# A change to a kernel

A Trainium2 kernel in Tile. Each change is traced through the code before it is run; then its result is given, and at the end why.

## The inputs

From the reference program:

~~~python
D_MODEL = 1024
BATCH = 1
SEQ = 512
DEPTH = 2
DEC_BATCH = 8
DEC_SEQ = 16
PAST_LEN = 128
CHUNK = 64
N_MIXERS = 2
N_A = (DEPTH + 1) // 2
N_B = DEPTH // 2
EPS = 1e-5
EXPAND = 2
D_INNER = EXPAND * D_MODEL
SSM_HEAD_DIM = 64
SSM_HEADS = D_INNER // SSM_HEAD_DIM
SSM_STATE = 128
SSM_GROUPS = 8
HEADS_PER_GROUP = SSM_HEADS // SSM_GROUPS
GN = SSM_GROUPS * SSM_STATE
CONV_WIDTH = 4
CONV_DIM = D_INNER + 2 * GN
SSD_CHUNK = CHUNK
A_PROJ = D_INNER + CONV_DIM + SSM_HEADS
NORM_GROUP = D_INNER // SSM_GROUPS
G_WIDTH = EXPAND * D_MODEL
G_CHUNK = 128
G_GROUPS = 8
G_GROUP_DIM = G_WIDTH // G_GROUPS
B_PROJ = 3 * G_WIDTH
kernel_name = 'hybrid_ssd_gmlp_streaming_step'
_drawn_inputs = setup_inputs
def setup_inputs(seed: int = 0) -> dict:
    key = jax.random.key(seed)
    ks = jax.random.split(key, 20)
    f32 = jnp.float32
    def nrm(k, shape, scale):
        return scale * jax.random.normal(k, shape, f32)
    x_prompt = nrm(ks[0], (BATCH, SEQ, D_MODEL), 1.0)
    x_sample = nrm(ks[1], (DEC_BATCH, DEC_SEQ, D_MODEL), 1.0)
    cache_conv = nrm(ks[2], (N_A, DEC_BATCH, CONV_WIDTH - 1, CONV_DIM), 1.0)
    state_ssm = nrm(ks[3], (N_A, DEC_BATCH, SSM_HEADS, SSM_HEAD_DIM, SSM_STATE), 0.1)
    norm_w = 1.0 + nrm(ks[4], (DEPTH, D_MODEL), 0.1)
    final_norm_w = 1.0 + nrm(ks[5], (D_MODEL,), 0.1)
    a_w_in = nrm(ks[6], (N_A, D_MODEL, A_PROJ), D_MODEL ** -0.5)
    a_conv_w = nrm(ks[7], (N_A, CONV_WIDTH, CONV_DIM), CONV_WIDTH ** -0.5)
    a_conv_b = nrm(ks[8], (N_A, CONV_DIM), 0.02)
    dt0 = jnp.exp(jax.random.uniform(ks[9], (N_A, SSM_HEADS), f32, math.log(1e-3), math.log(1e-1)))
    a_dt_bias = dt0 + jnp.log(-jnp.expm1(-dt0))
    a_log = jnp.log(jax.random.uniform(ks[10], (N_A, SSM_HEADS), f32, 1.0, 16.0))
    a_d = 1.0 + nrm(ks[11], (N_A, SSM_HEADS), 0.1)
    a_norm_w = 1.0 + nrm(ks[12], (N_A, D_INNER), 0.1)
    a_w_out = nrm(ks[13], (N_A, D_INNER, D_MODEL), D_INNER ** -0.5)
    b_w_in = nrm(ks[14], (N_B, D_MODEL, B_PROJ), D_MODEL ** -0.5)
    b_ln_w = 1.0 + nrm(ks[15], (N_B, G_WIDTH), 0.1)
    b_ln_b = nrm(ks[16], (N_B, G_WIDTH), 0.02)
    b_w_sp = nrm(ks[17], (N_B, G_GROUPS, G_CHUNK, G_CHUNK), G_CHUNK ** -0.5)
    b_b_sp = 1.0 + nrm(ks[18], (N_B, G_GROUPS, G_CHUNK), 0.1)
    b_w_out = nrm(ks[19], (N_B, G_WIDTH, D_MODEL), G_WIDTH ** -0.5)
    return {'x_prompt': x_prompt, 'x_sample': x_sample,
            'cache_conv': cache_conv, 'state_ssm': state_ssm,
            'norm_w': norm_w, 'final_norm_w': final_norm_w,
            'a_w_in': a_w_in, 'a_conv_w': a_conv_w, 'a_conv_b': a_conv_b,
            'a_dt_bias': a_dt_bias, 'a_log': a_log, 'a_d': a_d,
            'a_norm_w': a_norm_w, 'a_w_out': a_w_out,
            'b_w_in': b_w_in, 'b_ln_w': b_ln_w, 'b_ln_b': b_ln_b,
            'b_w_sp': b_w_sp, 'b_b_sp': b_b_sp, 'b_w_out': b_w_out}
def setup_inputs(seed=0):
    import zlib
    import numpy as np
    out = dict(_drawn_inputs(seed))
    spreads = {}
    factors = {'b_ln_b': 2.911}
    for name, (base, spread) in spreads.items():
        noise = np.random.default_rng([zlib.crc32(name.encode()), seed]).standard_normal(out[name].shape)
        drawn = base * np.exp(spread * noise) if base else spread * noise
        out[name] = __import__('jax').numpy.asarray(drawn.astype(out[name].dtype))
    for name, factor in factors.items():
        out[name] = (out[name] * factor).astype(out[name].dtype)
    return out
~~~

## The kernel

This version passes the check below.

~~~python
from collections import deque
from contextlib import ExitStack
import concourse.bass as bass
import concourse.tile as tile
from concourse import mybir
from concourse._compat import with_exitstack
F32 = mybir.dt.float32
F32R = mybir.dt.float32r
I32 = mybir.dt.int32
AF = mybir.ActivationFunctionType
ALU = mybir.AluOpType
PSUM = bass.MemoryType.PSUM
P = 128
D = 1024
NT = 640
TT = 5
KD = D // P
HEADS = 32
GROUPS = 8
EPS = 1e-5
STEP = (-2 ** (-13 / 27), 2 ** (-4 / 9), -2 ** (-1 / 3))
SEED = 0x5EF9B8AF - 2 ** 31
HALVES = ((0, 384), (384, 640))
_C = {}
_off = 0
for _n, _w in (("nw0", 8), ("ident", 128), ("dtb", 32), ("alog", 32), ("sel", 32), ("blk", 8),
               ("triP", 128), ("triS", 128), ("sufP", 128), ("sufS", 128),
               ("convw", 128), ("convb", 32), ("dskip", 16), ("anw", 16), ("lnw", 16), ("lnb", 16)):
    _C[_n] = (_off, _off + _w)
    _off += _w
NCST = _off
NCST1 = _C["triP"][0]
@with_exitstack
def hybrid_step(ctx: ExitStack, tc: tile.TileContext, xin, xT0, cst, wdt, cache, wA, wAo, h0in, wB, wBv, wBo,
                lnwb, spc, bsp, nwb, y_out, nconv_out, sspP_out, sspS_out, v_out):
    nc = tc.nc
    V, S, G, T = nc.vector, nc.scalar, nc.gpsimd, nc.tensor
    const = ctx.enter_context(tc.tile_pool(name="const", bufs=1))
    wpool = ctx.enter_context(tc.tile_pool(name="wpool", bufs=3))
    npool = ctx.enter_context(tc.tile_pool(name="npool", bufs=1))
    small = ctx.enter_context(tc.tile_pool(name="small", bufs=4))
    ps_in = ctx.enter_context(tc.tile_pool(name="ps_in", bufs=2, space=PSUM))
    ps_m = ctx.enter_context(tc.tile_pool(name="ps_m", bufs=2, space=PSUM))
    ps_y = ctx.enter_context(tc.tile_pool(name="ps_y", bufs=2, space=PSUM))
    ps_op = ctx.enter_context(tc.tile_pool(name="ps_op", bufs=2, space=PSUM))
    h1 = const.tile([P, TT, D], F32, name="h1")
    csb = const.tile([P, NCST], F32, name="csb")
    ones = const.tile([P, P], F32, name="ones")
    V.memset(ones, 1.0)
    S.activation(small.tile([P, 1], F32, name="pre"), ones[:, 0:1], AF.Exp)
    def C(n):
        a, b = _C[n]
        return csb[:, a:b]
    ident, triP, triS = C("ident"), C("triP"), C("triS")
    def mm(out, lhsT, rhs, start=True, stop=True):
        T.matmul(out, lhsT=lhsT, rhs=rhs, start=start, stop=stop)
    def rsqrt(src, eps, n, src2=None):
        x = small.tile([P, n], F32, name="rx", tag="rx")
        r = small.tile([P, n], F32, name="rr", tag="rr")
        t = small.tile([P, n], F32, name="rt", tag="rt")
        if src2 is None:
            V.tensor_scalar(x, src, eps, None, ALU.add)
        else:
            V.scalar_tensor_tensor(x, src, eps, src2, ALU.add, ALU.add)
        V.tensor_scalar(r.bitcast(I32), x.bitcast(I32), 1, None, ALU.logical_shift_right)
        V.tensor_scalar(r.bitcast(I32), r.bitcast(I32), -1.0, float(0x5F3759DF if n > 1 else SEED), ALU.mult, ALU.add)
        for k in range(3):
            if n > 1:
                V.tensor_tensor(out=t, in0=r, in1=r, op=ALU.mult)
                V.scalar_tensor_tensor(t, t, -0.5, x, ALU.mult, ALU.mult)
                V.scalar_tensor_tensor(r, t, 1.5, r, ALU.add, ALU.mult)
            else:
                V.scalar_tensor_tensor(t, r, r, x, ALU.mult, ALU.mult)
                V.scalar_tensor_tensor(r, t, -3 * STEP[k] ** 2, r, ALU.add, ALU.mult)
        return r
    def wsplit(eng, pool, src, scale=None):
        raw = (pool or wpool).tile([P, 1024], F32, name="raw", tag="raw", bufs=2)
        nc.sync.dma_start(out=raw, in_=src)
        H = wpool.tile([P, 1024], F32R, name="wh", tag="wh", bufs=4)
        L = wpool.tile([P, 1024], F32R, name="wl", tag="wl", bufs=4)
        if scale is None:
            S.copy(out=H, in_=raw)
            eng.tensor_tensor(out=L, in0=raw, in1=H.bitcast(F32), op=ALU.subtract)
        else:
            S.activation(H, raw, AF.Identity, scale=scale)
            V.scalar_tensor_tensor(L, raw, scale, H.bitcast(F32), ALU.mult, ALU.subtract)
        return H, L
    class Stream:
        def __init__(self, srcs, ahead):
            self.srcs, self.ahead, self.got, self.n, self.pools = srcs, ahead, [], 0, {}
        def fill(self, ahead):
            while len(self.got) < min(len(self.srcs), self.n + ahead):
                i = len(self.got)
                self.got.append(wsplit(G if i in on_pool else V, self.pools.get(i), *self.srcs[i]))
        def first(self, n, between):
            raw = wpool.tile([P, 1024], F32, name="raw", tag="raw", bufs=2)
            H = wpool.tile([P, 1024], F32R, name="wh", tag="wh", bufs=4)
            L = wpool.tile([P, 1024], F32R, name="wl", tag="wl", bufs=4)
            for i in range(n):
                sl = slice(i * 1024 // n, (i + 1) * 1024 // n)
                nc.sync.dma_start(out=raw[:, sl], in_=self.srcs[0][0][:, sl])
                between(i)
                S.copy(out=H[:, sl], in_=raw[:, sl])
                V.tensor_tensor(out=L[:, sl], in0=raw[:, sl], in1=H[:, sl].bitcast(F32), op=ALU.subtract)
            self.got.append(None)
            self.n = 1
            return H, L
        def next(self, ahead=None):
            self.fill(1 + (self.ahead if ahead is None else ahead))
            r = self.got[self.n]
            self.got[self.n] = None
            self.n += 1
            return r
    def norm_tiles():
        xH = npool.tile([P, KD, NT], F32R, name="xH", tag="xH")
        xL = npool.tile([P, KD, NT], F32R, name="xL", tag="xL")
        return xH, xL
    def norm_first(zp, rb):
        xH, xL = norm_tiles()
        xt = zp.tile([P, KD, NT], F32, name="xt")
        nc.sync.dma_start(out=csb[:, :8], in_=cst[:, :8])
        nc.sync.dma_start(out=xt[:, 0, :], in_=xT0[0])
        dw = zp.tile([P, KD, HEADS], F32, name="dw")
        nc.sync.dma_start(out=dw, in_=wdt)
        dHL = zp.tile([P, KD, 2, HEADS], F32R, name="dHL")
        S.copy(out=dHL[:, :, 0], in_=dw)
        V.tensor_tensor(out=dHL[:, :, 1], in0=dw, in1=dHL[:, :, 0].bitcast(F32), op=ALU.subtract)
        W = stream.first(2, lambda i: [nc.sync.dma_start(out=xt[:, k, :], in_=xT0[k]) for k in ((1,), range(2, KD))[i]])
        nc.sync.dma_start(out=csb[:, 8:NCST1], in_=cst[:, 8:NCST1])
        acc = [zp.tile([P, NT], F32, name=f"sqa{i}") for i in range(2)]
        for k in range(KD):
            w = C("nw0")[:, k:k + 1]
            S.activation(xH[:, k, :], xt[:, k, :], AF.Identity, scale=w)
            V.scalar_tensor_tensor(xL[:, k, :], xt[:, k, :], w, xH[:, k, :].bitcast(F32), ALU.mult, ALU.subtract)
        stream.fill(1)
        warm = ps_op.tile([P, 512], F32, name="warm", tag="op")
        for _ in range(13):
            mm(warm[:, :P], ones, ones)
        pdt, px0 = [[pool.tile([P, 512], F32, name="pin", tag=tag)[:, :b - a] for a, b in HALVES]
                    for pool, tag in ((ps_y, "y"), (ps_in, "in"))]
        def dt_step(k):
            lw = dHL[:, k].rearrange("p a h -> p (a h)")
            for (a, b), o in zip(HALVES, pdt):
                mm(o[:64], lw, xH[:, k, a:b], start=(k == 0), stop=False)
                mm(o[:64], lw, xL[:, k, a:b], start=False, stop=(k == KD - 1))
        dt_step(0)
        for k in range(KD):
            if k + 1 < KD:
                dt_step(k + 1)
            for h in range(2):
                in_proj_step(W, (xH, xL), px0[h], h, k)
        dtT = zp.tile([64, NT], F32, name="dtT")
        for (a, b), o in zip(HALVES, pdt):
            S.copy(out=dtT[:, a:b], in_=o[:64])
        for k in range(KD):
            if k < 2:
                S.activation(acc[k], xt[:, k, :], AF.Square, scale=1.0 / 32)
            else:
                S.activation(xt[:, k, :], xt[:, k, :], AF.Square, scale=1.0 / 32)
                (V if k % 2 else G).tensor_tensor(out=acc[k % 2], in0=acc[k % 2], in1=xt[:, k, :], op=ALU.add)
        V.tensor_tensor(out=acc[0], in0=acc[0], in1=acc[1], op=ALU.add)
        rs = small.tile([P, TT], F32, name="rs0")
        def fin():
            pms = ps_m.tile([P, TT], F32, name="pms", tag="m")
            for t in range(TT):
                mm(pms[:, t:t + 1], acc[0][:, t * P:(t + 1) * P], ones[:, 0:1])
            V.tensor_copy(rs, rsqrt(pms, EPS, TT))
            ptd = ps_m.tile([P, TT, HEADS], F32, name="ptd", tag="m")
            for t in range(TT):
                mm(ptd[:, t, :], dtT[:, t * P:(t + 1) * P], C("sel")[:64])
            return ptd
        def half(a, b):
            pb = ps_m.tile([P, 512], F32, name="pb", tag="m")
            for t in range(a // P, b // P):
                dg = zp.tile([P, P], F32, name="dg", tag="dg", bufs=2)
                V.tensor_scalar(dg, ident, rs[:, t:t + 1], None, ALU.mult)
                mm(pb[:, t * P - a:(t + 1) * P - a], ones, dg)
            S.copy(out=rb[:, a:b], in_=pb[:, :b - a])
        return (xH, xL), px0, rs, fin, half
    def norm_tile(t, zp, nwt):
        ss = small.tile([P, 1], F32, name="ss")
        xs = zp.tile([P, D], F32, name=f"xs{t}")
        S.activation(xs, h1[:, t, :], AF.Square, scale=1.0 / 32, accum_out=ss)
        rs = rsqrt(ss, EPS, 1)
        V.scalar_tensor_tensor(xs, h1[:, t, :], rs, nwt, ALU.mult, ALU.mult)
        return xs
    def norm_transpose(xHL, t, xs):
        xH, xL = xHL
        tsl = slice(t * P, (t + 1) * P)
        for kk in range(2):
            pt = ps_y.tile([P, 4, P], F32, name="pt", tag="y")
            for k in range(4):
                T.transpose(out=pt[:, k, :], in_=xs[:, (4 * kk + k) * P:(4 * kk + k + 1) * P], identity=ident)
            hv = xH[:, 4 * kk:4 * kk + 4, tsl]
            S.copy(out=hv, in_=pt)
            V.tensor_tensor(out=xL[:, 4 * kk:4 * kk + 4, tsl], in0=pt, in1=hv.bitcast(F32), op=ALU.subtract)
    def in_proj_step(W, xT, o, h, k):
        (wH, wL), (xH, xL) = W, xT
        a, b = HALVES[h]
        ks = slice(k * P, (k + 1) * P)
        mm(o, wH[:, ks], xH[:, k, a:b], start=(k == 0), stop=False)
        mm(o, wH[:, ks], xL[:, k, a:b], start=False, stop=False)
        mm(o, wL[:, ks], xH[:, k, a:b], start=False, stop=(k == KD - 1))
    def token_sums(sq):
        ps = ps_m.tile([P, NT // 4], F32, name="pss", tag="m")
        sv = sq.rearrange("p (t j c) -> p j t c", j=4, c=32)
        for j in range(4):
            mm(ps[32 * j:32 * j + 32].rearrange("p (t c) -> p t c", c=32), ones[:, 0:32], sv[:, j])
        tr = small.tile([P, NT // 4], F32, name="tr", tag="tr", bufs=1)
        V.transpose(out=tr, in_=ps)
        return tr.rearrange("p (t c) -> p t c", c=32)[:, :, 0]
    side = deque()
    def pump(n=1):
        for _ in range(min(n, len(side))):
            side.popleft()()
    def in_proj(W, xT, pool=None, tag="in", at=(1, 3, 5, 7, 9, 11, 13)):
        outs = []
        for h, (a, b) in enumerate(HALVES):
            o = (pool or ps_in).tile([P, 512], F32, name="pin", tag=tag)[:, :b - a]
            outs.append(o)
            for k in range(KD):
                in_proj_step(W, xT, o, h, k)
                if 8 * h + k in at:
                    pump()
        return outs
    def out_proj(Ws, ys, acc, pieces=range(2 * TT), banks="oyoyoyoyoy", after=None, at=(1, 3)):
        for p in pieces:
            t, dh = p // 2, p % 2
            tsl = slice(t * P, (t + 1) * P)
            dsl = slice(dh * 512, (dh + 1) * 512)
            ps = bank(banks[p], "pop")
            n = len(ys)
            for i in range(n):
                (wH, wL), (yH, yL) = Ws[i], ys[i]
                mm(ps, yH[:, tsl], wH[:, dsl], start=(i == 0), stop=False)
                mm(ps, yL[:, tsl], wH[:, dsl], start=False, stop=False)
                mm(ps, yH[:, tsl], wL[:, dsl], start=False, stop=(i == n - 1))
            acc(ps, t, dsl)
            if after is not None:
                after(t, dsl, dh)
            if p in at:
                pump()
    def bank(b, n):
        return {"o": ps_op, "y": ps_y, "m": ps_m}[b].tile([P, 512], F32, name=n, tag={"o": "op"}.get(b, b))
    def split(dst_pool, src, tag, bufs=1):
        y = dst_pool.tile([P, 2, NT], F32R, name="yHL", tag=tag, bufs=bufs)
        S.copy(out=y[:, 0], in_=src)
        V.tensor_tensor(out=y[:, 1], in0=src, in1=y[:, 0].bitcast(F32), op=ALU.subtract)
        return y[:, 0], y[:, 1]
    def wo(g):
        return [(wAo[f], C("anw")[:, f:f + 1]) for f in (2 * g, 2 * g + 1)]
    units, names = [], []
    for g in range(GROUPS):
        part = [("x0", wA[16 + 2 * g]), ("x1", wA[17 + 2 * g])] if g != 1 else []
        part += [("B", wA[32 + g]), ("C", wA[40 + g]), ("z0", wA[2 * g])]
        if 0 < g < GROUPS - 1:
            part += [("o",) + w for w in wo(g - 1)]
        part.append(("z1", wA[2 * g + 1]))
        if g == 0:
            part += [("x0", wA[18]), ("x1", wA[19])]
        names += [p[0] for p in part]
        units += [p[1:] for p in part]
    units += wo(GROUPS - 2) + wo(GROUPS - 1)
    units += [(wBv[i],) for i in range(16)]
    for g in range(GROUPS):
        units += [(wB[f],) for f in (2 * g, 16 + 2 * g)]
        if 0 < g < GROUPS - 1:
            units += [(wBo[f],) for f in (2 * g - 2, 2 * g - 1)]
        units += [(wB[f],) for f in (2 * g + 1, 17 + 2 * g)]
    units += [(wBo[f],) for f in (12, 13, 14, 15)]
    on_pool = {3, 4, 5, 6} | {i for i, n in enumerate(names) if n in ("C","z0")}
    stream = Stream(units, 2)
    with ExitStack() as ca:
        ap = ca.enter_context(tc.tile_pool(name="ap", bufs=1))
        w1 = ca.enter_context(tc.tile_pool(name="w1", bufs=2))
        cp = ExitStack()
        pp = cp.enter_context(tc.tile_pool(name="pp", bufs=1))
        rb = ap.tile([P, NT], F32, name="rb")
        xT, px0, rs, norm_fin, norm_half = norm_first(pp, rb)
        ptds = []
        side.append(lambda: ptds.append(norm_fin()))
        side += [lambda h=h: norm_half(*h) for h in HALVES]
        px1 = in_proj(stream.next(), xT, ps_op, "op", at=(2, 10, 12))
        ptd = ptds[0]
        nc.sync.dma_start(out=csb[:, NCST1:], in_=cst[:, NCST1:])
        cw = ap.tile([P, 160], F32, name="cw")
        V.tensor_scalar(cw, csb[:, _C["convw"][0]:_C["convb"][1]], 0.5, None, ALU.mult)
        nea = ap.tile([P, HEADS], F32, name="nea")
        S.activation(nea, C("alog"), AF.Exp)
        xr = pp.tile([P, TT, HEADS], F32, name="xr")
        for t in range(TT):
            V.scalar_tensor_tensor(xr[:, t], ptd[:, t], rs[:, t:t + 1], C("dtb"), ALU.mult, ALU.add)
        u = pp.tile([P, TT, HEADS], F32, name="u")
        V.scalar_tensor_tensor(u, xr, -1.0, xr, ALU.mult, ALU.min)
        S.activation(u, u, AF.Exp)
        z = pp.tile([P, TT, HEADS], F32, name="z")
        V.tensor_scalar(z, u, 2.0, None, ALU.add)
        V.reciprocal(out=z, in_=z)
        V.tensor_tensor(out=z, in0=u, in1=z, op=ALU.mult)
        z2 = pp.tile([P, TT, HEADS], F32, name="z2")
        V.tensor_tensor(out=z2, in0=z, in1=z, op=ALU.mult)
        V.tensor_scalar(u, z2, 1.0 / 17, None, ALU.mult)
        for d in (15, 13, 11, 9, 7, 5, 3):
            V.scalar_tensor_tensor(u, u, 1.0 / d, z2, ALU.add, ALU.mult)
        V.tensor_scalar(z, z, 2.0, None, ALU.mult)
        V.scalar_tensor_tensor(u, u, 1.0, z, ALU.add, ALU.mult)
        dt = ap.tile([P, TT, HEADS], F32, name="dt")
        V.scalar_tensor_tensor(dt, xr, 0.0, u, ALU.max, ALU.add)
        dtA = pp.tile([P, TT, HEADS], F32, name="dtA")
        V.scalar_tensor_tensor(dtA, dt, -1.0, nea.rearrange("p (o h) -> p o h", o=1).broadcast_to([P, TT, HEADS]),
                               ALU.mult, ALU.mult)
        la = ap.tile([P, TT, HEADS], F32, name="la")
        esu = ap.tile([P, TT, HEADS], F32, name="esu")
        elt = ap.tile([P, HEADS], F32, name="elt")
        etot = ap.tile([P, 12, HEADS], F32, name="etot")
        V.tensor_copy(etot[:, 0:4, :], dtA[:, 0:4, :])
        V.tensor_tensor(out=etot[:, 4:12, :], in0=dtA[:, 4:5, :].broadcast_to([P, 8, HEADS]),
                        in1=C("blk").rearrange("p (b o) -> p b o", o=1).broadcast_to([P, 8, HEADS]), op=ALU.mult)
        dram = ca.enter_context(tc.tile_pool(name="dram", bufs=1, space=bass.MemoryType.DRAM))
        laT = pp.tile([HEADS, 2, NT], F32, name="laT")
        laD = dram.tile([HEADS, 2, NT], F32, name="laD")
        def cum_sums():
            pla = ps_m.tile([P, 2, TT, HEADS], F32, name="pla", tag="m")
            for t in range(TT):
                mm(pla[:, 0, t, :], triS if t == 4 else triP, dtA[:, t, :])
                mm(pla[:, 1, t, :], C("sufS") if t == 4 else C("sufP"), dtA[:, t, :])
            S.copy(out=la, in_=pla[:, 0])
            S.activation(esu, pla[:, 1], AF.Exp)
            S.activation(elt, la[:, 4, :], AF.Exp)
            ptot = ps_op.tile([P, 12, HEADS], F32, name="ptot", tag="op")
            mm(ptot, ones, etot)
            S.activation(etot, ptot, AF.Exp)
        def by_heads(a, b):
            plt = ps_y.tile([HEADS, 512], F32, name="plt", tag="y")
            for t in range(a // P, b // P):
                T.transpose(out=plt[:, t * P - a:(t + 1) * P - a], in_=la[:, t, :], identity=ident)
            S.copy(out=laT[:, 0, a:b], in_=plt[:, :b - a])
            if b == NT:
                S.activation(laT[:, 1], laT[:, 0], AF.Exp)
                nc.sync.dma_start(out=laD, in_=laT)
        def conv_io(g):
            cch = w1.tile([P, 4, 8, 3], F32, name="cch", tag="cch")
            nc.sync.dma_start(out=cch, in_=cache[g])
            return cch, w1.tile([P, 4, 9, 3], F32, name="nconv", tag="nconv")
        def conv_tile(o0, o1, ft, j, cch, nconv):
            xp = w1.tile([P, 667], F32, name="xp", tag="xp")
            xps = xp[:, 515:667].rearrange("p (b j) -> p b j", j=19)
            G.memset(xp[:, 0:3], 0.0)
            G.tensor_copy(out=xps[:, :, 0:3], in_=cch[:, j])
            V.tensor_tensor(out=xp[:, 3:387], in0=o0, in1=rb[:, 0:384], op=ALU.mult)
            V.tensor_tensor(out=xp[:, 387:515], in0=o1[:, 0:128], in1=rb[:, 384:512], op=ALU.mult)
            V.tensor_tensor(out=xps[:, :, 3:19], in0=o1[:, 128:256].rearrange("p (b j) -> p b j", j=16),
                            in1=rb[:, 512:640].rearrange("p (b j) -> p b j", j=16), op=ALU.mult)
            G.tensor_copy(out=nconv[:, j, 0, :], in_=xp[:, 512:515])
            G.tensor_copy(out=nconv[:, j, 1:9, :], in_=xps[:, :, 16:19])
            acc = w1.tile([P, 667], F32, name="acc", tag="acc")
            S.activation(acc[:, 0:664], xp[:, 0:664], AF.Identity, scale=cw[:, 4 * ft:4 * ft + 1],
                         bias=cw[:, 128 + ft:129 + ft])
            for k in range(1, 4):
                V.scalar_tensor_tensor(acc[:, 0:664], xp[:, k:k + 664], cw[:, 4 * ft + k:4 * ft + k + 1], acc[:, 0:664],
                                       ALU.mult, ALU.add)
            xc = w1.tile([P, NT], F32, name="xc", tag="xc", bufs=5)
            accs = acc[:, 515:667].rearrange("p (b j) -> p b j", j=19)[:, :, 0:16]
            xcs = xc[:, 512:].rearrange("p (b j) -> p b j", j=16)
            for o, a in ((xc[:, :512], acc[:, :512]), (xcs, accs)):
                S.activation(o, a, AF.Tanh)
                V.scalar_tensor_tensor(o, o, 1.0, a, ALU.add, ALU.mult)
            return xc
        cio = conv_io(0)
        pB = in_proj(stream.next(), xT, ps_y, "y")
        xcs = [conv_tile(*o, ft, j, *cio) for j, (o, ft) in enumerate(((px0, 0), (px1, 1), (pB, 16)))]
        side += [cum_sums] + [lambda h=h: by_heads(*h) for h in HALVES]
        pC = in_proj(stream.next(), xT, at=(2, 9, 11))
        pump(9)
        cz = ap.tile([P, 4, 2, 2, 16], F32, name="cz")
        V.memset(cz, 0.0)
        cp.close()
        wk = ca.enter_context(tc.tile_pool(name="wk", bufs=2))
        xcs.append(conv_tile(*pC, 24, 3, *cio))
        pend = {}
        for g in range(GROUPS):
            last = g == GROUPS - 1
            hsl = slice(4 * g, 4 * g + 4)
            if g > 1:
                cio = conv_io(g)
                xcs = [conv_tile(*in_proj(stream.next(), xT), 2 * g, 0, *cio)]
                side.append(pss_)
                xcs.append(conv_tile(*in_proj(stream.next(), xT, at=(9,)), 2 * g + 1, 1, *cio))
                pump(9)
            h0 = []
            for i in range(2):
                h_ = wk.tile([P, 4, 4, 64], F32, name="h0", tag="h0", bufs=2)
                nc.sync.dma_start(out=h_, in_=h0in[g, i])
                h0.append(h_)
            xdt = wk.tile([P, TT, 4, 64], F32, name="xdt", tag="xdt", bufs=1)
            xw = wk.tile([P, TT, 4, 64], F32, name="xw", tag="xw", bufs=1)
            Bt = wk.tile([P, TT, P], F32, name="Bt", tag="Bt", bufs=1)
            def to_tokens(j, ta, tb):
                n = tb - ta
                tp = ps_y.tile([P, n, P], F32, name="tp", tag="y")
                for t in range(ta, tb):
                    T.transpose(out=tp[:, t - ta, :], in_=xcs[j][:, t * P:(t + 1) * P], identity=ident)
                if j == 2:
                    S.copy(out=Bt[:, ta:tb, :], in_=tp)
                    if tb == TT:
                        stack_sample()
                else:
                    xv = tp.rearrange("p t (r q) -> p t r q", q=64)
                    h_ = slice(4 * g + 2 * j, 4 * g + 2 * j + 2)
                    r_ = slice(2 * j, 2 * j + 2)
                    dv = dt[:, ta:tb, h_].rearrange("p t (r o) -> p t r o", o=1).broadcast_to([P, n, 2, 64])
                    V.tensor_tensor(out=xdt[:, ta:tb, r_], in0=xv, in1=dv, op=ALU.mult)
                    ev = esu[:, ta:tb, h_].rearrange("p t (r o) -> p t r o", o=1).broadcast_to([P, n, 2, 64])
                    G.tensor_tensor(out=xw[:, ta:tb, r_], in0=xdt[:, ta:tb, r_], in1=ev, op=ALU.mult)
            stk = wk.tile([P, 4, 384], F32R, name="stk", tag="stk", bufs=1)
            stkf = stk.bitcast(F32)
            def stack_sample():
                hl = wk.tile([P, 2, 384], F32R, name="hl", tag="CBm", bufs=1)
                xv, Bv = xw[:, 4].rearrange("p r q -> p (r q)"), Bt[:, 4, :]
                S.copy(out=hl[:, 0, 256:], in_=Bv)
                V.tensor_tensor(out=hl[:, 1, 256:], in0=Bv, in1=hl[:, 0, 256:].bitcast(F32), op=ALU.subtract)
                S.copy(out=hl[:, 0, :256], in_=xv)
                V.tensor_tensor(out=hl[:, 1, :256], in0=xv, in1=hl[:, 0, :256].bitcast(F32), op=ALU.subtract)
                d = dram.tile([P, 2, 384], F32, name="dhl", tag="dhl", bufs=2)
                nc.sync.dma_start(out=d, in_=hl.bitcast(F32))
                dv = d.rearrange("(b s t) c f -> s c t b f", s=2, t=16)
                for s2 in range(2):
                    for c, (xc_, bc) in enumerate(((0, 0), (0, 1), (1, 0), (1, 1))):
                        ps = slice(64 * s2 + 16 * c, 64 * s2 + 16 * c + 16)
                        if xc_ == bc:
                            nc.sync.dma_start(out=stkf[ps], in_=dv[s2, bc])
                        else:
                            nc.sync.dma_start(out=stkf[ps, :, :256], in_=dv[s2, xc_, :, :, :256])
                            nc.sync.dma_start(out=stkf[ps, :, 256:], in_=dv[s2, bc, :, :, 256:])
            Es = {}
            def decay(r):
                h = 4 * g + r
                E_ = Es[r] = wk.tile([P, TT, P], F32, name="E", tag="E", bufs=4)
                nc.sync.dma_start(out=E_.rearrange("p t q -> p (t q)"), in_=laD[h:h + 1, 0, :].broadcast_to([P, NT]))
                for t in range(TT):
                    S.activation(E_[:, t, :], E_[:, t, :], AF.Relu, bias=la[:, t, h:h + 1], scale=-1.0)
                S.activation(E_, E_, AF.Exp, scale=-1.0)
            def queue(j, *rs):
                side.extend([lambda s_=s_: to_tokens(j, *s_) for s_ in ((0, 4), (4, 5))])
                for r in rs:
                    decay(r)
            if g:
                queue(0, *(() if g == 1 else (0,)))
                o = in_proj(stream.next(), xT, ps_m, "m", at=(3, 7, 11, 14))
                xcs.append(conv_tile(*o, 16 + g, 2, *cio))
                queue(1, *(() if g == 1 else (1,)))
                o = in_proj(stream.next(), xT, at=(3, 7, 11, 14))
                xcs.append(conv_tile(*o, 24 + g, 3, *cio))
                queue(2, *((0, 1, 2, 3) if g == 1 else (2, 3)))
            else:
                queue(0, 0)
                queue(1, 1)
                queue(2, 2, 3)
            x0, x1, Bf, Cf = xcs
            if g == 1:
                side.append(pss_)
            xs_ = (x0, x1)
            nc.sync.dma_start(out=nconv_out[g], in_=cio[1])
            def gate_in(at):
                zr = wk.tile([P, NT], F32, name="zr", tag="zr", bufs=2)
                for (a, b), o in zip(HALVES, in_proj(stream.next(), xT, at=at)):
                    V.tensor_tensor(out=zr[:, a:b], in0=o, in1=rb[:, a:b], op=ALU.mult)
                return zr
            zrs = [gate_in((1, 4, 7, 10, 12, 14) if g == 0 else (2, 6, 10, 14))]
            if g == 0:
                zrs.append(gate_in(()))
                for t in range(TT):
                    nc.sync.dma_start(out=h1[:, t, :], in_=xin[t])
            hs = wk.tile([P, 4, 4, 64], F32, name="hs", tag="hs", bufs=1)
            def prompt_states(t2):
                st = ps_op.tile([P, 2, 4, 64], F32, name="st", tag="op")
                for t in (2 * t2, 2 * t2 + 1):
                    mm(st[:, t % 2], Bt[:, t, :], xw[:, t])
                for t in (2 * t2, 2 * t2 + 1):
                    if t == 0:
                        S.copy(out=hs[:, 0], in_=st[:, 0])
                    else:
                        ev = etot[:, t, hsl].rearrange("p (r o) -> p r o", o=1).broadcast_to([P, 4, 64])
                        V.tensor_tensor(out=hs[:, t], in0=hs[:, t - 1], in1=ev, op=ALU.mult)
                        V.tensor_tensor(out=hs[:, t], in0=st[:, t % 2], in1=hs[:, t], op=ALU.add)
                if t2:
                    nc.sync.dma_start(out=sspP_out[g], in_=hs[:, 3])
            yss = wk.tile([P, 4, 64], F32, name="yss", tag="yss", bufs=1)
            def old_states():
                Cs = Cf[:, 512:640].rearrange("p (q e j) -> p q e j", q=4, e=2)
                for e in range(2):
                    V.tensor_copy(cz[:, :, e, e, :], Cs[:, :, e, :])
                yq = ps_op.tile([P, 4, 64], F32, name="yq", tag="op")
                for e in range(2):
                    for q in range(4):
                        mm(yq[32 * q:32 * q + 32], cz[:, q, e].rearrange("p a j -> p (a j)"),
                           h0[q // 2][:, (2 * q + e) % 4], start=(e == 0), stop=(e == 1))
                V.tensor_tensor(out=yss, in0=yq, in1=elt[:, hsl].rearrange("p (r o) -> p r o", o=1).broadcast_to([P, 4, 64]),
                                op=ALU.mult)
                for b in range(8):
                    hv = h0[b // 4][:, b % 4]
                    ev = etot[:, 4 + b, hsl].rearrange("p (r o) -> p r o", o=1).broadcast_to([P, 4, 64])
                    G.tensor_tensor(out=hv, in0=hv, in1=ev, op=ALU.mult)
            CBm = wk.tile([P, TT, P], F32, name="CBm", tag="CBm", bufs=1)
            def cb_prompt():
                cb = ps_m.tile([P, 4, P], F32, name="cb", tag="m")
                for t in range(4):
                    mm(cb[:, t, :], Bf[:, t * P:(t + 1) * P], Cf[:, t * P:(t + 1) * P])
                V.tensor_tensor(out=CBm[:, 0:4, :], in0=cb,
                                in1=triP.rearrange("p (o t) -> p o t", o=1).broadcast_to([P, 4, P]), op=ALU.mult)
            def cb_sample():
                cb = ps_m.tile([P, P], F32, name="cb4", tag="m")
                mm(cb, Bf[:, 512:640], Cf[:, 512:640])
                V.tensor_tensor(out=CBm[:, 4, :], in0=cb, in1=triS, op=ALU.mult)
            ssd = [lambda: prompt_states(0), old_states, cb_prompt, lambda: prompt_states(1), cb_sample]
            if 0 < g < GROUPS - 1:
                Wo = [stream.next(), stream.next()]
                some = lambda a, b: out_proj(Wo, *pend[g - 1], range(a, b), "yyomoooyoo")
                ssd[0]()
                some(0, 1)
                ssd[1]()
                ssd[2]()
                some(1, 2)
                ssd[3]()
                ssd[4]()
                some(2, 5)
            elif last:
                side.extend(ssd)
                zrs.append(gate_in((1, 3, 5, 7, 9, 11, 13)))
                pump(9)
            else:
                side.extend(ssd)
                xin1 = in_proj(stream.next(), xT, at=(1, 3, 5, 8, 10))
                pump(9)
                cio1 = conv_io(1)
            ys = []
            def mask(i):
                for e in range(2):
                    (G if i and (last or e) else V).tensor_tensor(out=Es[2 * i + e], in0=Es[2 * i + e], in1=CBm, op=ALU.mult)
            def pair(i):
                Ms = [Es[2 * i], Es[2 * i + 1]]
                yA = ps_y.tile([P, 512], F32, name="yA", tag="y")
                yB = ps_y.tile([P, 512], F32, name="yB", tag="y")
                ela = wk.tile([P, 384], F32, name="ela", tag="ela", bufs=1)
                for e in range(2):
                    h = 4 * g + 2 * i + e
                    nc.sync.dma_start(out=ela[64 * e:64 * e + 64], in_=laD[h:h + 1, 1, 128:512].broadcast_to([64, 384]))
                for t in range(1, 4):
                    mm(yB[:, t * P:(t + 1) * P], hs[:, t - 1, 2 * i:2 * i + 2, :], Cf[:, t * P:(t + 1) * P])
                mm(yB[:, 0:P], yss[:, 2 * i:2 * i + 2, :], ident, stop=False)
                for e in range(2):
                    mm(yB[64 * e:64 * e + 64, 0:P], xdt[:, 4, 2 * i + e, :], Ms[e][:, 4, :], start=False)
                for t in range(4):
                    for e in range(2):
                        mm(yA[64 * e:64 * e + 64, t * P:(t + 1) * P], xdt[:, t, 2 * i + e, :], Ms[e][:, t, :])
                V.tensor_tensor(out=ela, in0=yB[:, 128:512], in1=ela, op=ALU.mult)
                y = wk.tile([P, NT], F32, name="y", tag="y", bufs=2)
                dsk = C("dskip")[:, 2 * g + i:2 * g + i + 1]
                V.scalar_tensor_tensor(y[:, 512:640], xs_[i][:, 512:640], dsk, yB[:, 0:128], ALU.mult, ALU.add)
                V.scalar_tensor_tensor(y[:, 0:512], xs_[i][:, 0:512], dsk, yA, ALU.mult, ALU.add)
                V.tensor_tensor(out=y[:, 128:512], in0=y[:, 128:512], in1=ela, op=ALU.add)
                ys.append(y)
            def new_states(i, g=g, h0=h0, stk=stk):
                st = [ps_m.tile([P, 2, 4, 64], F32, name="st2", tag="m") for _ in range(2)]
                for q in range(2):
                    for e in range(2):
                        ps = slice(64 * e, 64 * e + 64)
                        mm(st[e][:, q], stk[ps, 2 * i + q, 256:], stk[ps, 2 * i + q, :256])
                hv = h0[i].rearrange("p (q e) r c -> p e q r c", e=2)
                for e in range(2):
                    V.tensor_tensor(out=hv[:, e], in0=st[e], in1=hv[:, e], op=ALU.add)
                nc.sync.dma_start(out=sspS_out[g, i], in_=h0[i])
            yHL = []
            def gate(i):
                y, zr = ys[i], zrs[i]
                th = wk.tile([P, NT], F32, name="th", tag="E", bufs=4)
                S.activation(th, zr, AF.Tanh, scale=0.5)
                V.scalar_tensor_tensor(th, th, 1.0, zr, ALU.add, ALU.mult)
                V.tensor_tensor(out=y, in0=y, in1=th, op=ALU.mult)
                yHL.append(split(npool, y, "xHxL"[2 * i:2 * i + 2]) if last else split(wk, y, f"yg{i}"))
                S.activation(y, y, AF.Square, scale=1.0 / 16)
            def pss_(g=g, ys=ys, yHL=yHL):
                rg = rsqrt(token_sums(ys[0]), 4 * EPS, TT)
                def acc(ps, t, dsl):
                    V.scalar_tensor_tensor(h1[:, t, dsl], ps, rg[:, t:t + 1], h1[:, t, dsl], ALU.mult, ALU.add)
                pend[g] = (yHL, acc)
            states = [lambda q=q, f=new_states: f(q) for q in range(2)]
            mask(0)
            pair(0)
            mask(1)
            if g == 0:
                nxcs = [conv_tile(*xin1, 2, 0, *cio1)]
                side.extend(states)
                nxcs.append(conv_tile(*in_proj(stream.next(), xT, at=(1, 15)), 3, 1, *cio1))
                pair(1)
                gate(0)
                gate(1)
            elif not last:
                some(5, 10)
                pair(1)
                gate(0)
                side.extend(states)
                zrs.append(gate_in((3, 10)))
                pump(9)
                gate(1)
            else:
                gate(0)
                Wo = [stream.next(), stream.next()]
                side.extend(states)
                out_proj(Wo, *pend[g - 1], range(0, 4), "ooyo", at=(0, 3))
                pair(1)
                gate(1)
                out_proj(Wo, *pend.pop(g - 1), range(4, 10))
            V.tensor_tensor(out=ys[0], in0=ys[0], in1=ys[1], op=ALU.add)
            if g == 0:
                xcs, cio = nxcs, cio1
        pss_()
    out_proj([stream.next(), stream.next()], *pend.pop(GROUPS - 1))
    with ExitStack() as cb_:
        bp = cb_.enter_context(tc.tile_pool(name="bp", bufs=1))
        hT = hH, hL = norm_tiles()
        rsb = bp.tile([P, 8, 2, P], F32, name="rsb")
        def row_sums(q, g4):
            pr = ps_m.tile([P, 4, P], F32, name="pr", tag="m")
            mm(pr, ones, spt[:, q, 4 * g4:4 * g4 + 4, :])
            S.copy(out=rsb[:, 4 * g4:4 * g4 + 4, q, :], in_=pr)
        v = bp.tile([P, TT, 4, 512], F32, name="v", tag="v")
        st6 = bp.tile([P, TT, 4, 6], F32, name="st6")
        def v_tile(Wv, vb, t, mid=lambda: None):
            tsl = slice(t * P, (t + 1) * P)
            ps = bank("oomm"[(vb * TT + t) % 4], "pv")
            for k in range(KD):
                wH, wL = Wv[k // 2]
                ws = slice((k % 2) * 512, (k % 2) * 512 + 512)
                mm(ps, hH[:, k, tsl], wH[:, ws], start=(k == 0), stop=False)
                mm(ps, hL[:, k, tsl], wH[:, ws], start=False, stop=False)
                mm(ps, hH[:, k, tsl], wL[:, ws], start=False, stop=(k == KD - 1))
                if k == 3:
                    mid()
                if t == 4 and k % 2:
                    stream.fill(k // 2 + 1)
            S.activation(v[:, t, vb, :], ps, AF.Gelu)
            V.bn_stats(out=st6[:, t, vb, :], in_=v[:, t, vb, :])
            if vb == 3:
                mv = small.tile([P, 2], F32, name="mv")
                V.bn_aggr(out=mv, in_=st6[:, t])
                rs = rsqrt(mv[:, 1:2], EPS, 1)
                for q in range(4):
                    V.tensor_scalar(v[:, t, q, :], v[:, t, q, :], mv[:, 0:1], rs, ALU.subtract, ALU.mult)
        cv = ExitStack()
        rpool = cv.enter_context(tc.tile_pool(name="rpool", bufs=2))
        stream.pools.update({stream.n + i: rpool for i in range(16) if i % 4 > 1})
        with tc.tile_pool(name="xsp", bufs=1) as xsp:
            nw1 = xsp.tile([P, D], F32, name="nw1")
            nc.sync.dma_start(out=nw1, in_=nwb[0])
            Wv = [stream.next(0) for _ in range(4)]
            spt = bp.tile([P, 2, 8, P], F32, name="spt")
            nc.sync.dma_start(out=spt, in_=spc)
            bsb = bp.tile([P, 8, 2, P], F32, name="bsb")
            nc.sync.dma_start(out=bsb, in_=bsp)
            G.memset(spt[64:128, 0, :, 0:64], 0.0)
            fnw_sb = bp.tile([P, D], F32, name="fnw_sb")
            nc.sync.dma_start(out=fnw_sb, in_=nwb[1])
            xss = [norm_tile(t, xsp, nw1) for t in range(2)]
            norm_transpose(hT, 0, xss[0])
            row_sums(0, 0)
            row_sums(0, 1)
            def next_norm(t):
                norm_transpose(hT, t, xss[t])
                if t + 1 < TT:
                    xss.append(norm_tile(t + 1, xsp, nw1))
            for t in range(TT):
                v_tile(Wv, 0, t, (lambda: next_norm(t + 1)) if t + 1 < TT else lambda: None)
        for vb in range(1, 4):
            Wv = [stream.next(0) for _ in range(4)]
            for t in range(TT):
                v_tile(Wv, vb, t)
                if vb == 2 and t < 2:
                    row_sums(1, t)
        cv.close()
        wk = cb_.enter_context(tc.tile_pool(name="wkb", bufs=2))
        def accB(ps, t, dsl):
            V.scalar_tensor_tensor(h1[:, t, dsl], ps, 0.5, h1[:, t, dsl], ALU.mult, ALU.add)
        prev = []
        for g in range(GROUPS):
            yHL = []
            for i in range(2):
                f = 2 * g + i
                if i and 0 < g < GROUPS - 1:
                    out_proj([stream.next(), stream.next()], prev, accB, banks="oommoommoo")
                uu = wk.tile([P, NT], F32, name="uu", tag="uu", bufs=2)
                for (a, b), o in zip(HALVES, in_proj(stream.next(), hT)):
                    S.activation(uu[:, a:b], o, AF.Gelu)
                th = wk.tile([P, NT], F32, name="thb", tag="thb", bufs=1)
                for (a, b), o in zip(HALVES, in_proj(stream.next(), hT)):
                    S.activation(th[:, a:b], o, AF.Tanh, scale=0.5)
                    V.scalar_tensor_tensor(th[:, a:b], th[:, a:b], 1.0, o, ALU.add, ALU.mult)
                V.tensor_tensor(out=uu, in0=uu, in1=th, op=ALU.mult)
                sp = ps_y.tile([P, 4, P], F32, name="sp", tag="y")
                sq = ps_y.tile([P, P], F32, name="sq", tag="y")
                vc = slice((f % 4) * P, (f % 4) * P + P)
                for t in range(4):
                    mm(sp[:, t, :], v[:, t, f // 4, vc], spt[:, 0, g, :])
                mm(sq, v[:, 4, f // 4, vc], spt[:, 1, g, :])
                lw, lb = C("lnw")[:, f:f + 1], C("lnb")[:, f:f + 1]
                qb = wk.tile([P, 2, P], F32, name="qb", tag="qb", bufs=1)
                V.scalar_tensor_tensor(qb, rsb[:, g], lb, bsb[:, g], ALU.mult, ALU.add)
                sb = wk.tile([P, TT, P], F32, name="sb", tag="sb", bufs=1)
                V.scalar_tensor_tensor(sb[:, 0:4], sp, lw, qb[:, 0:1, :].broadcast_to([P, 4, P]), ALU.mult, ALU.add)
                V.scalar_tensor_tensor(sb[:, 4], sq, lw, qb[:, 1, :], ALU.mult, ALU.add)
                if g < 4:
                    vb, vs = f // 2, slice((f % 2) * 256, (f % 2) * 256 + 256)
                    lwb = wk.tile([P, 2, 256], F32, name="lwb", tag="lwb", bufs=1)
                    nc.sync.dma_start(out=lwb, in_=lnwb[vb, :, :, vs])
                    G.tensor_tensor(out=lwb[:, 0], in0=v[:, 4, vb, vs], in1=lwb[:, 0], op=ALU.mult)
                    G.tensor_tensor(out=lwb[:, 0], in0=lwb[:, 0], in1=lwb[:, 1], op=ALU.add)
                    nc.sync.dma_start(out=v_out[:, vb, vs], in_=lwb[:, 0])
                y = uu
                V.tensor_tensor(out=y, in0=uu, in1=sb.rearrange("p a b -> p (a b)"), op=ALU.mult)
                yHL.append(split(wk, y, "yh", 4))
            prev2, prev = prev, yHL
        oo = bp.tile([P, TT, D], F32, name="oo", tag="v")
        ssf = bp.tile([P, TT, 2], F32, name="ssf")
        def final(t, dsl, dh):
            o = oo[:, t]
            S.activation(o[:, dsl], h1[:, t, dsl], AF.Square, scale=1.0 / 32, accum_out=ssf[:, t, dh:dh + 1])
            G.tensor_tensor(out=h1[:, t, dsl], in0=h1[:, t, dsl], in1=fnw_sb[:, dsl], op=ALU.mult)
            if dh == 0:
                return
            r = rsqrt(ssf[:, t, 0:1], EPS, 1, ssf[:, t, 1:2])
            for d in (slice(0, 512), slice(512, 1024)):
                if t >= TT - 2 and d.start:
                    V.tensor_scalar(h1[:, t, d], h1[:, t, d], r, None, ALU.mult)
                else:
                    S.activation(h1[:, t, d], h1[:, t, d], AF.Identity, scale=r)
                nc.sync.dma_start(out=y_out[t, :, d], in_=h1[:, t, d])
        banks = "oommoommoo"
        out_proj([stream.next(), stream.next()], prev2, accB, banks=banks)
        out_proj([stream.next(), stream.next()], prev, accB, banks=banks, after=final)
def _layout(i):
    import numpy as np
    f32 = np.float32
    ac = np.ascontiguousarray
    x = np.concatenate([i["x_prompt"].reshape(512, D), i["x_sample"].reshape(128, D)], 0).reshape(TT, P, D)
    c = np.zeros((P, NCST), f32)
    def put(n, a):
        c[:a.shape[0], _C[n][0]:_C[n][1]] = a
    p = np.arange(P)
    same = (p[:, None] // 16) == (p[None, :] // 16)
    put("ident", np.eye(P, dtype=f32))
    put("triP", (p[:, None] <= p[None, :]).astype(f32))
    put("triS", ((p[:, None] <= p[None, :]) & same).astype(f32))
    put("sufP", (p[:, None] > p[None, :]).astype(f32))
    put("sufS", ((p[:, None] > p[None, :]) & same).astype(f32))
    put("blk", ((p[:, None] // 16) == np.arange(8)[None, :]).astype(f32))
    put("sel", (np.arange(64)[:, None] % 32 == np.arange(32)[None, :]).astype(f32))
    put("nw0", i["norm_w"][0].reshape(KD, P).T)
    put("alog", np.broadcast_to(i["a_log"][0][None, :], (P, HEADS)))
    put("dtb", np.broadcast_to(i["a_dt_bias"][0][None, :], (P, HEADS)))
    put("convw", i["a_conv_w"][0].reshape(4, 32, P).transpose(2, 1, 0).reshape(P, 128))
    put("convb", i["a_conv_b"][0].reshape(32, P).T)
    put("dskip", np.repeat(i["a_d"][0], 64).reshape(16, P).T)
    put("anw", i["a_norm_w"][0].reshape(16, P).T)
    put("lnw", i["b_ln_w"][0].reshape(16, P).T)
    put("lnb", i["b_ln_b"][0].reshape(16, P).T)
    order = np.array([[2 * g, 2 * g + 1, 16 + g, 24 + g] for g in range(GROUPS)])
    cache = i["cache_conv"][0].reshape(8, 3, 32, P).transpose(2, 3, 0, 1)[order].transpose(0, 2, 1, 3, 4)
    def ftiles(w):
        n = w.shape[1] // P
        return w.reshape(KD, P, n, P).transpose(2, 1, 0, 3).reshape(n, P, 1024)
    wA = i["a_w_in"][0]
    h0 = i["state_ssm"][0].reshape(2, 4, GROUPS, 4, 64, P).transpose(2, 0, 5, 1, 3, 4)
    wB = i["b_w_in"][0]
    wBuz = np.concatenate([wB[:, :2048], wB[:, 4096:]], 1)
    wBv = wB[:, 2048:4096].reshape(4, 2, P, 4, 512).transpose(3, 0, 2, 1, 4).reshape(16, P, 1024)
    lnwb = np.stack([i["b_ln_w"][0].reshape(4, 512), i["b_ln_b"][0].reshape(4, 512)], 1)
    lnwb = np.broadcast_to(lnwb[:, None], (4, P, 2, 512))
    wsp = i["b_w_sp"][0]
    spc = np.zeros((P, 2, 8, P), f32)
    spc[:, 0] = wsp.transpose(2, 0, 1)
    ws = wsp[:, :16, :16].transpose(2, 0, 1)
    for b in range(8):
        spc[16 * b:16 * b + 16, 1, :, 16 * b:16 * b + 16] = ws
    bsp = np.stack([i["b_b_sp"][0], np.tile(i["b_b_sp"][0][:, :16], (1, 8))], 1)
    bsp = np.broadcast_to(bsp[None], (P, 8, 2, P))
    nwb = np.broadcast_to(np.stack([i["norm_w"][1], i["final_norm_w"]])[:, None, :], (2, P, D))
    return {k: ac(a) for k, a in dict(
        xin=x, xT0=x.reshape(NT, D).T.reshape(KD, P, NT), cst=c, wdt=wA[:, 6144:].reshape(KD, P, HEADS).transpose(1, 0, 2), cache=cache, wA=ftiles(wA[:, :6144]), wAo=i["a_w_out"][0].reshape(16, P, D), h0in=h0,
        wB=ftiles(wBuz), wBv=wBv, wBo=i["b_w_out"][0].reshape(16, P, D), lnwb=lnwb, spc=spc, bsp=bsp, nwb=nwb).items()}
_OUTS = [("y", (TT, P, D)), ("nconv", (GROUPS, P, 4, 9, 3)), ("sspP", (GROUPS, P, 4, 64)),
         ("sspS", (GROUPS, 2, P, 4, 4, 64)), ("vs", (P, 4, 512))]
def kernel(**inputs):
    import numpy as np
    import concourse.bacc as _bacc
    import concourse.tile as _tile
    from concourse import mybir as _mybir
    from concourse.bass_utils import run_bass_kernel_spmd as _run
    arrays = _layout({k: np.asarray(a) for k, a in inputs.items()})
    nc = _bacc.Bacc("TRN2", target_bir_lowering=False, num_devices=1)
    args = [nc.dram_tensor(n, a.shape, _mybir.dt.from_np(a.dtype), kind="ExternalInput").ap() for n, a in arrays.items()]
    for n, shape in _OUTS:
        args.append(nc.dram_tensor("out_" + n, shape, F32, kind="ExternalOutput").ap())
    with _tile.TileContext(nc) as tc, tc.manual_schedule(engines={_mybir.EngineType.PE}):
        hybrid_step(tc, *args)
    r = _run(nc, [arrays], core_ids=[0]).results[0]
    y, nconv, sspP, sspS, vs = (np.asarray(r["out_" + n]) for n, _ in _OUTS)
    y = y.reshape(NT, D)
    order = np.array([[2 * g, 2 * g + 1, 16 + g, 24 + g] for g in range(GROUPS)])
    raw = np.empty((9, 3, 32, P), np.float32)
    raw[:, :, order] = nconv.transpose(3, 4, 0, 2, 1)
    nconv = raw.reshape(9, 3, 4096)
    sspP = sspP.transpose(0, 2, 3, 1).reshape(1, 1, HEADS, 64, P)
    sspS = sspS.transpose(1, 3, 0, 4, 5, 2).reshape(1, 8, HEADS, 64, P)
    ac = np.ascontiguousarray
    return (ac(y[:512].reshape(1, 512, D)), ac(y[512:].reshape(8, 16, D)), ac(nconv[0:1][None]), ac(sspP),
            ac(nconv[1:][None]), ac(sspS), ac(vs.reshape(1, 8, 16, 2048)))
~~~

## The check

Each version is built for the chip and then run in the instruction-level simulator with its race detector on. The run must end, and the outputs must be finite and agree with the reference within bounds. A version can fail by a data race, a semaphore race, a deadlock, NaN or inf, wrong values, a read of memory that it has not written, or a refusal by the build. The simulator fills memory that was never written with NaN and refuses most reads of bytes that still belong to an earlier tile. Tile gives a tile its slot at its first write; tiles of one tag take their slots in the order in which the code first writes them, while other ready work may be reordered; a deadlock over slots is found when the kernel is built. The race detector takes semaphore waits and drains, with what follows from them, as order. Queue order serves between TensorE's matmuls and transposes, except in the row-tile case below; on another engine it does not order a compute instruction's write after an earlier compute instruction's read, whatever the distance. It also counts as data races, when nothing orders them, two engines on one PSUM bank and 32-partition quadrant, reads included; two matmuls from different row tiles of one tiling mode into one bank and quadrant; and two Pool instructions in which different Q7 cores both read or both write the same 16 partitions, the cores being counted from each operand's start partition. A wait on an engine's compute instruction covers its earlier compute instructions. Most reads of SBUF or PSUM bytes last written under another tensor's name are refused, padding included.

## Change 1, to the kernel above

~~~diff
--- before.py
+++ after.py
@@ -242,13 +242,17 @@
                 pump()
     def bank(b, n):
         return {"o": ps_op, "y": ps_y, "m": ps_m}[b].tile([P, 512], F32, name=n, tag={"o": "op"}.get(b, b))
-    def split(dst_pool, src, tag, bufs=1):
+    def split(dst_pool, src, tag, bufs=1, scale=None):
         y = dst_pool.tile([P, 2, NT], F32R, name="yHL", tag=tag, bufs=bufs)
-        S.copy(out=y[:, 0], in_=src)
-        V.tensor_tensor(out=y[:, 1], in0=src, in1=y[:, 0].bitcast(F32), op=ALU.subtract)
+        if scale is None:
+            S.copy(out=y[:, 0], in_=src)
+            V.tensor_tensor(out=y[:, 1], in0=src, in1=y[:, 0].bitcast(F32), op=ALU.subtract)
+        else:
+            S.activation(y[:, 0], src, AF.Identity, scale=scale)
+            V.scalar_tensor_tensor(y[:, 1], src, scale, y[:, 0].bitcast(F32), ALU.mult, ALU.subtract)
         return y[:, 0], y[:, 1]
     def wo(g):
-        return [(wAo[f], C("anw")[:, f:f + 1]) for f in (2 * g, 2 * g + 1)]
+        return [(wAo[f],) for f in (2 * g, 2 * g + 1)]
     units, names = [], []
     for g in range(GROUPS):
         part = [("x0", wA[16 + 2 * g]), ("x1", wA[17 + 2 * g])] if g != 1 else []
@@ -577,7 +581,8 @@
                 S.activation(th, zr, AF.Tanh, scale=0.5)
                 V.scalar_tensor_tensor(th, th, 1.0, zr, ALU.add, ALU.mult)
                 V.tensor_tensor(out=y, in0=y, in1=th, op=ALU.mult)
-                yHL.append(split(npool, y, "xHxL"[2 * i:2 * i + 2]) if last else split(wk, y, f"yg{i}"))
+                w = C("anw")[:, 2 * g + i:2 * g + i + 1]
+                yHL.append(split(npool, y, "xHxL"[2 * i:2 * i + 2], scale=w) if last else split(wk, y, f"yg{i}", scale=w))
                 S.activation(y, y, AF.Square, scale=1.0 / 16)
             def pss_(g=g, ys=ys, yHL=yHL):
                 rg = rsqrt(token_sums(ys[0]), 4 * EPS, TT)
@@ -729,7 +734,7 @@
                 return
             r = rsqrt(ssf[:, t, 0:1], EPS, 1, ssf[:, t, 1:2])
             for d in (slice(0, 512), slice(512, 1024)):
-                if t >= TT - 2 and d.start:
+                if t == TT - 1 and d.start:
                     V.tensor_scalar(h1[:, t, d], h1[:, t, d], r, None, ALU.mult)
                 else:
                     S.activation(h1[:, t, d], h1[:, t, d], AF.Identity, scale=r)
~~~

### Trace

1. The hunks, in the diff's order.
 - `split` gains `scale=None`. The old two lines become the `None` branch. A new branch writes `y[:, 0]` on ScalarE with `AF.Identity, scale=scale` and `y[:, 1]` on VectorE with `scalar_tensor_tensor`. The tile is `yHL`, [P, 2, NT] F32R, with tags `yg0`/`yg1` (wk), `xH`/`xL` (npool) and `yh` (wkb).
 - `wo(g)` returns 1-tuples, so `wsplit` takes its unscaled branch for `wAo`. Tags `raw`, `wh`, `wl`.
 - `gate` forms `w = C("anw")[:, 2 * g + i:2 * g + i + 1]` and passes it to `split`.
 - `final` changes `t >= TT - 2` to `t == TT - 1`, which moves tile 3's second half from VectorE to ScalarE.
 No pool, PSUM bank, shape or hand-written semaphore changes.

2. Algebra of the move. `out_proj` computes `yH[:, tsl]` against `wH[:, dsl]`. The contraction runs over partitions, which are the 128 channels of tile f. Before, partition p of `wAo[f]` was multiplied by `anw[p, f]`; now partition p of y is. The product summed over p is the same. Does column f match the tile? `wo(g)` used f = 2g and 2g+1 in that order, and `Ws[i]` is paired with `ys[i]`. `gate(i)` uses 2g+i. For g = 0, i = 1 both give column 1; g = 3, i = 0 gives 6; g = 7, i = 1 gives 15, the last of the 16 columns. `_layout` puts `a_norm_w.reshape(16, P).T`, so [p, f] is channel 128f+p. The pairing holds.

3. Is the norm statistic disturbed? After `split`, `S.activation(y, y, AF.Square, scale=1.0 / 16)` reads y itself. The new branch writes only `y[:, 0]` and `y[:, 1]` of `split`'s local tile, not `src`. So the squares are of the unweighted gated value, as RMS norm with a weight applied afterwards requires. `token_sums(ys[0])` then sees the same data as before, and `rg` still multiplies the PSUM result in `acc`. Closed by the destination operands in `split`.

4. The split's precision. H is the F32R form of y·w, and L is `src * scale - H` by `ALU.mult, ALU.subtract`: op0 on in0 and the scalar, then minus in1. The order is (src·w) − H, not its reverse. The weights now split as raw = H + L. The three products kept, yH·wH + yL·wH + yH·wL, again drop only L·L. With w near 1 ± 0.1, magnitudes barely move, so the error is of the former size.

5. Legality of the new operands. ScalarE: input y F32 in SBUF, scale a [P, 1] SBUF column, output F32R in SBUF. The Trainium skill's ScalarE page gives scale as an immediate or a per-partition pointer operand. VectorE: in0 = y and in1 = `y[:, 0].bitcast(F32)` are both SBUF tensors from partition 0, and the scalar is an fp32 [P, 1] pointer from partition 0. The skill's VectorE page warns of a hang when two SBUF inputs start in different quadrants; here both start in quadrant 0, so that condition is not met. Shapes are [P, 640] on all three sides. F32R outputs from this same instruction form are written in `norm_first` (`xL`), with the same operand kinds. Nothing accumulates in low precision.

6. Who writes the `anw` bytes before the first new read? `NCST1` is `triP`'s start, and `anw` lies after it. The DMA `csb[:, NCST1:]` from `cst[:, NCST1:]` is issued just after the `px1` projection. The first reader used to be `wsplit` of `wo(0)` in group 1; now it is `gate(0)` of group 0. Is that too early? The same DMA feeds `convw` in `cw`, written long before `gate(0)`, in program order after the DMA. Tile tracks the read-after-write on `csb`, and `_layout` fills all 16 columns. No unwritten read.

7. The `units` list. `part += [("o",) + w for w in wo(g - 1)]` now gives ("o", wAo[f]); `p[1:]` gives a 1-tuple. `wsplit(..., *self.srcs[i])` then calls with src only and scale None. The tail `units += wo(GROUPS - 2) + wo(GROUPS - 1)` also gives 1-tuples. Lengths are unchanged, so stream positions and `stream.pools` indices stay put.
 Which engine makes L? `G if i in on_pool else V`. Group 0 gives indices 0 to 7: x0, x1, B, C, z0, z1, x0, x1, so {3, 4, 5, 6} holds C, z0, z1, x0. The name test takes only "C" and "z0". No "o" unit, and no tail unit beyond `names`, lands on Pool. The subtraction stays on VectorE, reading raw and H, both F32 SBUF views from partition 0.

8. Could slot order or a cycle appear? `raw` is first written by its DMA, `wh` by ScalarE, `wl` by VectorE, in the same calls in the same order. `yHL` is first written by ScalarE at the same place in `gate`. The weights lost one input (`csb`), and the y split gained that same constant, loaded once and never released mid-kernel. No new wait points from an early instruction to a late one. In the last group, `split(npool, ..., "xH")` still follows the final `gate_in`, which is the last reader of the normalised input, and `xL` with `gate(1)` follows as well. No deadlock.

9. Races in `gate`. Sequence: V writes y by mult; S reads y and w and writes `y[:, 0]`; V reads y, w and `y[:, 0]` and writes `y[:, 1]`; S overwrites y by Square. The last must follow V's read of y. Tile records that write-after-read, as it did for the old `tensor_tensor`, which also read `src`. The later `V.tensor_tensor(out=ys[0], in0=ys[0], in1=ys[1])` is ordered after both Squares by data dependence. Readers of `yHL` on TensorE wait on both writers. Closed.

10. Other callers of `split`: part B calls `split(wk, y, "yh", 4)`. The fourth positional is still `bufs`, and scale stays None. Unchanged.

11. `final`: for t = 0 to 2 both halves were on ScalarE already. For t = 3, d.start = 512 now runs `S.activation(h1[:, 3, 512:], ..., AF.Identity, scale=r)`; t = 4 keeps VectorE. `r` is a [P, 1] F32 tile from `rsqrt` with n = 1. Its tag `rr` rotates over 4 slots of `small`; with r for t = 3 alive, t = 4 takes another slot, and the release waits on all accessors, the ScalarE one included. The Pool multiply by `fnw_sb` writes `h1` before, the DMA reads after; both are tracked by Tile. The value is the same h1·r.

12. Space: no new tile, and every `yHL` keeps its shape and tag. No sum is needed.

13. Weighing up. No step left a fault. The riskiest new access is the earlier read of `anw` in group 0's `gate`, closed by `nc.sync.dma_start(out=csb[:, NCST1:], in_=cst[:, NCST1:])`. The next is the Square that follows `split`, closed by `split` writing only its own tile. The forecast is that the version builds, ends and agrees with the reference.

Verdict before the run: it passes the check (chance of passing: 96 in 100).

### Result

The version passed the check.

## Why change 1 passed

A near version deadlocked:

~~~text
DeadlockException: Deadlock detected!
Tile yHL_7586 (needed by I-7587, InstActivation from kernel.py::251) is waiting for a slot of tag 'yh' of pool 'wkb' (bufs=1); all of that tag's slots are held by yHL_7444.
Tile wh_7826 (needed by I-7828, InstTensorCopy from kernel.py::82) is waiting for a slot of tag 'wh' (without tag= or offset=, a tile's tag is its name) of pool 'wpool' (bufs=4); all of that tag's slots are held by wh_7592, wh_7651, wh_7733, wh_7739.
Tile qb_8093 (needed by I-8094, InstTensorScalarPtr from kernel.py::712) is waiting for a slot of tag 'qb' (without tag= or offset=, a tile's tag is its name) of pool 'wkb' (bufs=1); all of that tag's slots are held by qb_7951.
[cut]
~~~

From that version to this one:

~~~diff
--- before.py
+++ after.py
@@ -243,6 +243,6 @@
     def bank(b, n):
         return {"o": ps_op, "y": ps_y, "m": ps_m}[b].tile([P, 512], F32, name=n, tag={"o": "op"}.get(b, b))
-    def split(dst_pool, src, tag, scale=None):
-        y = dst_pool.tile([P, 2, NT], F32R, name="yHL", tag=tag, bufs=1)
+    def split(dst_pool, src, tag, bufs=1, scale=None):
+        y = dst_pool.tile([P, 2, NT], F32R, name="yHL", tag=tag, bufs=bufs)
         if scale is None:
             S.copy(out=y[:, 0], in_=src)
@@ -273,5 +273,5 @@
         units += [(wB[f],) for f in (2 * g + 1, 17 + 2 * g)]
     units += [(wBo[f],) for f in (12, 13, 14, 15)]
-    on_pool = {3, 4, 5, 6} | {i for i, n in enumerate(names) if n in ("o",)}
+    on_pool = {3, 4, 5, 6} | {i for i, n in enumerate(names) if n in ("C","z0")}
     stream = Stream(units, 2)
     with ExitStack() as ca:
@@ -583,5 +583,5 @@
                 V.tensor_tensor(out=y, in0=y, in1=th, op=ALU.mult)
                 w = C("anw")[:, 2 * g + i:2 * g + i + 1]
-                yHL.append(split(npool, y, "xHxL"[2 * i:2 * i + 2], w) if last else split(wk, y, f"yg{i}", w))
+                yHL.append(split(npool, y, "xHxL"[2 * i:2 * i + 2], scale=w) if last else split(wk, y, f"yg{i}", scale=w))
                 S.activation(y, y, AF.Square, scale=1.0 / 16)
             def pss_(g=g, ys=ys, yHL=yHL):
~~~

The place where this could most easily have broken is the signature of `split`, because part B still passes its fourth argument by position: `split(wk, y, "yh", 4)`. In this version `def split(dst_pool, src, tag, bufs=1, scale=None)` keeps that 4 as `bufs`. The gate calls name their weight, `scale=w`, so it cannot land in `bufs`.

The near version had `split(dst_pool, src, tag, scale=None)` with `bufs=1` fixed inside. The 4 became a scale and tag `yh` got one slot. The message shows both: "slot of tag 'yh' of pool 'wkb' (bufs=1)", held by yHL_7444, and I-7587 is an InstActivation in `split`, the scaled branch.

The code shows why one slot cannot serve. `prev` keeps a group's two tiles until the next group's `out_proj`, at `i` = 1, and that call needs both. At the end `prev2` and `prev` are alive together, four tiles. A second tile that waits for the first waits on matmuls of `out_proj`, most of which come, in the code, after matmuls that read the second. The waits for `wh` and `qb` in the message likely follow from that.

The deciding rule, a tile waits until a slot of its tag is free, comes from the message. Had the slots sufficed, part B's y would have been scaled by 4: not run.

On a chip. No chip run of this version is shown, and a pass in the simulator leaves that open.

The trace in hindsight. The forecast was right. Step 10 decided it: the fourth positional of the `yh` call is still `bufs`. It gave no count of live tiles; four are alive together at the end and four slots are given.

Step 8 is false in "`wl` by VectorE": for units in `on_pool`, the set containing the "C" and "z0" units, Pool writes `wl` first, by `eng.tensor_tensor`, as step 7 itself quoted. The conclusion stands, since the change leaves `on_pool` alone.

Step 13 named the earlier `anw` read as the riskiest access, yet the near run failed at the argument slot.

The pass settles, for the simulator, the `anw` read, the Square after `split` and tile 3's move to ScalarE.

To carry over. When a helper that allocates a tile gains a parameter, check every existing positional call against the new signature, and count the tiles of that tag alive at once against the `bufs` it then receives.
